# A change to a kernel

A Trainium2 kernel in raw Bass. Each change is traced through the code before it is run; then its result is given, and at the end why.

## The inputs

From the reference program:

~~~python
D_MODEL = 1024
BATCH = 1
SEQ = 256
DEPTH = 2
CTX_LEN = 256
GRID_W = 64
EPS = 1e-6
BR_WIDTH = D_MODEL // 2
N_BRANCH = 3
DA_SUB = 64
DA_VDIM = 2 * DA_SUB
DA_HEADS = BR_WIDTH // DA_VDIM
DA_QK = DA_HEADS * 2 * DA_SUB
BLOCK_Q = 128
ROPE_BASE = 10000.0
ROPE_NF = DA_SUB // 4
HY_WIDTH = BR_WIDTH
HY_SHORT = 3
HY_BANDS = 16
HY_EMB = 1 + 2 * HY_BANDS
HY_HIDDEN = 64
HY_TARGET = 1e-2
HY_FAST_DECAY = 0.3
HY_SLOW_DECAY = 1.5
HY_MIN_DECAY = math.log(HY_TARGET) / HY_SLOW_DECAY
HY_MAX_DECAY = math.log(HY_TARGET) / HY_FAST_DECAY
GM_WIDTH = BR_WIDTH
GM_GROUPS = 8
GM_CHUNK = 128
COL_K = 0
COL_V = COL_K + DA_QK
COL_Q = COL_V + BR_WIDTH
COL_GA = COL_Q + DA_QK
COL_HY = COL_GA + BR_WIDTH
COL_GB = COL_HY + 3 * HY_WIDTH
COL_GM = COL_GB + BR_WIDTH
COL_GC = COL_GM + 2 * GM_WIDTH
COL_MG = COL_GC + BR_WIDTH
COL_END = COL_MG + N_BRANCH * D_MODEL
DEPTH_2 = 1
HEAD_DIM = 64
ROPE_DIM = HEAD_DIM // 4
ROPE_THETA = 500000.0
NORM_EPS = 1e-6
ATTN_SCALE = HEAD_DIM ** -0.5
def setup_inputs(seed=0):
    out = dict(first_inputs(seed))
    for name, value in second_inputs(seed + 1).items():
        if name != "x":
            out[name + "_2"] = value
    return out
def setup_inputs(seed=0):
    import zlib
    import numpy as np
    out = dict(_drawn_inputs(seed))
    spreads = {}
    factors = {'ada_b': 2.77,
     'da_lambda': 6.628,
     'da_subln': 5.5,
     'hy_short_b': 3.892,
     'gm_ln_g': 8.0,
     'gm_ln_b': 8.0,
     'gm_bs': 3.044,
     'nsa_q_gain_2': 6.534,
     'nsa_kc_gain_2': 8.0,
     'nsa_ks_gain_2': 8.0,
     'nsa_kw_gain_2': 8.0,
     'nsa_pe_k_2': 8.0,
     'nsa_pe_v_2': 3.997,
     'moba_q_gain_2': 6.482,
     'moba_k_gain_2': 7.4,
     'g_ple_2': 3.849}
    for name, (base, spread) in spreads.items():
        noise = np.random.default_rng([zlib.crc32(name.encode()), seed]).standard_normal(out[name].shape)
        drawn = base * np.exp(spread * noise) if base else spread * noise
        out[name] = __import__('jax').numpy.asarray(drawn.astype(out[name].dtype))
    for name, factor in factors.items():
        out[name] = (out[name] * factor).astype(out[name].dtype)
    return out
~~~

## The kernel

This version passes the check below. Parts that the changes do not touch are left out, as marked.

~~~python
import math
import numpy as np
import concourse.bass as bass
from concourse import mybir
F32 = mybir.dt.float32
F32R = mybir.dt.float32r
I32 = mybir.dt.int32
ACT = mybir.ActivationFunctionType
ALU = mybir.AluOpType
AXX = mybir.AxisListType.X
P = 128
D = 1024
KT = D // P
TOK = 256
ALL = 2 * TOK
BR = 512
BT = BR // P
HEADS = 4
DEPTH = 2
EPS = 1e-6
RAW = 4
SPLIT = 4
AHEAD = 2
# ... lines 24 to 27 left out
EARLY_SEL = 10
KEPT_SEL = 6
# ... lines 30 to 35 stand in the diff
FT = D_FF // P
NCMP = 15
# ... lines 38 to 50 left out
QUAD = [(0, 0), (0, 1), (1, 0), (1, 1), (0, 2), (1, 2), (2, 0), (2, 1), (2, 2), (0, 3), (1, 3), (2, 3), (3, 0), (3, 1), (3, 2), (3, 3)] + \
# ... lines 52 to 54 left out
    for _ in range(3):
        scale = 2.0 ** (8 - math.ceil(math.log2(rest)))
        part = math.floor(rest * scale) / scale
# ... lines 58 to 67 left out
        self.t, self.kind, self.l, self.j, self.n, self.use = t, kind, l, j, n, use
def plan():
    tiles, extra, uses = [], {}, 0
    def add(kind, l, j, n, banks):
        nonlocal uses
        tiles.append(Tile(len(tiles), kind, l, j, n, uses))
        uses += banks
    def ada_part(l, g, qs):
# ... lines 76 to 78 left out
                tiles[-1].use = next(T.use for T in reversed(tiles) if T.kind == "ada" and T.j == (g, 0))
        if qs[-1] == 3:
            nonlocal uses
            extra["ada", l, g] = uses
            uses += 1
# ... lines 84 to 92 stand in the diff
        for g in range(4):
            tiles[-1 - g].use = tiles[-1].use
# ... lines 95 to 101 stand in the diff
                add(kind, l, j, n if kind == "q" else ALL, 1)
        rows("v", l, 4, ALL)
# ... lines 104 to 176 left out
    return tiles, extra
POOLED = ("x0", ("out", 0), ("out", 1), "g_ffn")
# ... lines 179 to 184 stand in the diff
        self.tiles, self.extra = plan()
        self.first = {}
        for T in self.tiles:
            self.first.setdefault((T.kind, T.l), T.t)
        self.sems, self.count, self.table, self.dry = {}, {}, {}, True
        self.memory()
        M, G = self.M, self.G
# ... lines 192 to 196 left out
    def mark(self, sem, *key):
        self.count[sem] = self.count.get(sem, 0) + 1
        if self.dry:
            assert key not in self.table, key
            self.table[key] = (sem, self.count[sem])
            return None, 1
        assert self.table[key] == (sem, self.count[sem]), key
        return self.sems[sem], 1
    def at(self, *key):
        if self.dry:
            return None, 0
        sem, value = self.table[key]
        return self.sems[sem], value
    def landing(self, name):
        if self.dry:
            assert name not in self.table
            self.table[name] = 16
            return None, 16
        return self.sems["in_" + name], 16
    def landed(self, name):
        if self.dry:
            return None, 0
        return self.sems["in_" + name], self.table[name]
    def also(self, *key):
# ... lines 221 to 231 stand in the diff
        nc, sb = self.nc, self.sb
        self.G = [nc.alloc_psum_tensor(f"gemm_bank{i}", [P, 512], F32) for i in range(4)]
        self.M = [nc.alloc_psum_tensor(f"misc_bank{i}", [P, 512], F32) for i in range(4)]
        self.raw = sb("raw", [P, RAW, 1024])
        self.whi = sb("whi", [P, SPLIT, 1024], F32R)
        self.wlo = sb("wlo", [P, SPLIT, 1024], F32R)
        self.x = sb("x", [P, KT, ALL])
        at = nc.sbuf_base
        self.hhi = sb("hhi", [P, KT, ALL], F32R)
        self.branch_out = nc.alloc_sbuf_tensor_at("branch_out", [P, KT, ALL], F32, offset=at)
        self.hlo = sb("hlo", [P, KT, ALL], F32R)
        at = nc.sbuf_base
        self.arena = sb("arena", [P, 24, ALL])
        self.arena_r = nc.alloc_sbuf_tensor_at("arena_r", [P, 24, ALL], F32R, offset=at)
        at = nc.sbuf_base
        self.y = sb("y", [P, 12, ALL])
        self.y_r = nc.alloc_sbuf_tensor_at("y_r", [P, 12, ALL], F32R, offset=at)
        self.tmp = sb("tmp", [P, 5, ALL])
        self.shared = sb("shared", [P, 2048])
        self.stat = sb("stat", [P, 40])
        self.sq_sum = sb("sq_sum", [P, ALL])
        self.hy_rs = sb("hy_rs", [P, BT])
        self.cond_w = sb("cond_w", [P, KT, 32])
# ... lines 255 to 261 stand in the diff
        self.cmp_xl = sb("cmp_xl", [P, 16, 2 * NCMP], F32R)
        self.cmp_hid = sb("cmp_hid", [P, 2, 2 * NCMP])
# ... lines 264 to 267 left out
        self.const_a = sb("const_a", [P, sum(c for _, _, c in CONST_A)])
        self.const_b = sb("const_b", [P, sum(c for _, _, c in CONST_B)])
        self.c = {}
        for whole, parts in ((self.const_0, CONST_0), (self.const_a, CONST_A), (self.const_b, CONST_B)):
            at = 0
            for name, rows, cols in parts:
                self.c[name] = whole[0:rows, at:at + cols]
                at += cols
# ... lines 276 to 282 stand in the diff
        self.dft = self.shared[:, 0:512].rearrange("p (a n) -> p a n", a=2)
# ... lines 284 to 330 left out
    def pe_bank(self, use):
        if use >= 4:
            self.pe.wait_ge(*self.at("evac", use - 4))
        return self.G[use % 4]
# ... lines 335 to 337 left out
            self.pe.wait_ge(*self.at("tile_lo", T.t))
# ... lines 339 to 347 left out
            self.pe.wait_ge(*self.at("tile_lo", T.t))
# ... lines 349 to 355 left out
    def pe_feature(self, T, bank, hi, lo, begun=None, col=0):
        at = TOK if T.kind in ("ffg", "ffu") else 0
        h_hi, h_lo = (self.mh, self.ml) if T.kind == "wout" else (self.hhi, self.hlo)
# ... lines 359 to 367 left out
    def pe_tiles(self, n):
        for _ in range(n):
            self.pe_tile(self.tiles[self.pe_next])
            self.pe_next += 1
    def pe_tile(self, T):
# ... lines 373 to 375 left out
        kind, j = T.kind, T.j
        if kind == "ada":
            pe.wait_ge(*self.raw_landed(T.t))
        else:
            pe.wait_ge(*self.at("tile_lo", T.t))
        if kind == "ada":
# ... lines 382 to 392 stand in the diff
            m = self.pe_feature(T, self.G[j % 2], hi, lo)
        elif kind in ("k", "q", "hy", "gu", "gate", "esel", "zc", "head", "wout", "wout2", "ffu", "pgate"):
# ... lines 395 to 398 left out
        elif kind in ("v", "gv", "vm", "vsg"):
# ... lines 400 to 443 left out
                pe.wait_ge(*self.at("evac", self.tiles[T.t - 1].use))
# ... lines 445 to 448 left out
        elif kind == "pproj":
            if j == 0:
                pe.wait_ge(*self.at("ple_lo"))
            for o in range(4):
                if j == 0:
                    pe.wait_ge(*self.at("down_r", 4 + o))
                for k in range(2):
                    c = slice((o * 2 + k) * P, (o * 2 + k + 1) * P)
                    t = slice(k * TOK, (k + 1) * TOK)
# ... lines 458 to 469 stand in the diff
        if T.j == 2:
            self.pe.wait_ge(*self.at("rstd", "g_ffn"))
        return self.M[T.use % 4]
    def pe_sum(self, stage, k, n, first=None, last=None):
        if stage in POOLED:
            if k == KT - 1:
                self.pe_pooled(stage, n)
            return
        first, last = k == 0 if first is None else first, k == KT - 1 if last is None else last
        self.pe.wait_ge(*self.at("sq", stage, k))
        self.pe.matmul(self.sum_bank.get(stage, self.M[0])[:, 0:n], self.c["mean_all"], self.tmp[:, k % 2, 0:n], start=first, stop=last).then_inc(*self.mark("pe_sum", "summed", stage, k))
    def pe_pooled(self, stage, n):
        bank = self.sum_bank.get(stage, self.M[0])[:, 0:n]
# ... lines 483 to 486 left out
    def hid(self, l):
        return self.tmp[0:64, 3, 0:TOK] if l else self.y[0:64, 0, 0:TOK]
    def pe_hidden(self, l, s):
        pe, c = self.pe, self.c
        hid = self.hid(l)
        if s:
            pe.wait_ge(*self.at("hid", l, 0))
        pe.matmul(self.M[1][0:64, 0:TOK], c[f"hy_w{s + 1}{l}"], hid if s else c["hy_z"], start=True, stop=True).then_inc(*self.mark("pe_filter", "hid_mm", l, s))
    def pe_taps(self, l):
        pe, hid = self.pe, self.hid(l)
        pe.wait_ge(*self.at("hid", l, 1))
        pe.wait_ge(*self.landed(f"hy_w3{l}"))
        for part in range(2):
# ... lines 500 to 508 left out
    def pe_tap_norm(self, l):
        pe, sq = self.pe, self.tap_rows(l)[1][:, 0, :]
# ... lines 511 to 523 left out
        for part in range(2):
# ... lines 525 to 528 left out
    def pe_front(self):
        pe = self.pe
# ... lines 531 to 550 stand in the diff
                pe.wait_ge(*self.at("tile_lo", T.t))
                self.pe_bank(T.use)
            if k == n:
                pe.wait_ge(*self.at("h", T.l, k))
                n += 1
# ... lines 556 to 562 stand in the diff
        self.pe.wait_ge(*self.at("sq", ("res", 0, s), k))
        self.pe.matmul(self.M[0][:, self.half(s)], self.c["mean_all"], self.tmp[:, k % 2, self.half(s)], start=(k == 0), stop=(k == KT - 1)).then_inc(*self.mark("pe_sum", "summed", ("res", 0, s), k))
    def pe_cross_queries(self, tiles):
        n = 0
        for step, (i, k) in enumerate(QUAD):
            T = tiles[i]
            if k == 0:
                self.pe.wait_ge(*self.at("tile_lo", T.t))
# ... lines 571 to 581 left out
            self.pe.wait_ge(*self.at("tile_lo", T.t))
# ... lines 583 to 615 left out
            pe.wait_ge(*self.at("evac", self.tiles[self.first[kind, l]].use + j % 4))
# ... lines 617 to 666 left out
                    pe.wait_ge(*self.at("evac", self.tiles[self.first["v", l]].use + 3))
# ... lines 668 to 793 left out
        for _ in range(count):
# ... lines 795 to 828 left out
        tiles = ((j, 6), (j, 7), (8 + j, 12 + j))
        for first, second in ((2, 0), (0, 1), (1, 2)) if i else ((0, 0), (1, 1), (2, 2)):
# ... lines 831 to 854 left out
        pe, mm, bank, n = self.pe, self.pe.matmul, self.pair_banks[p % 2][0], i + 1
# ... lines 856 to 862 left out
        for kind in range(2):
# ... lines 864 to 924 left out
        pe.wait_ge(*self.at("evac", self.tiles[self.first["vsg", 2]].use + 1))
# ... lines 926 to 964 left out
        self.pe_next = 0
# ... lines 966 to 974 left out
    def act_root(self, stage, n):
        self.act.wait_ge(*self.at("summed", stage, KT - 1))
        self.act.activation(self.tmp[:, 2, 0:n], self.sum_bank.get(stage, self.M[0])[:, 0:n], ACT.Sqrt, bias=self.c["eps"]).then_inc(*self.mark("act_root", "root", stage))
    def act_hi(self):
        t, act = self.act_next, self.act
        if t < len(self.tiles) and self.tiles[t].kind != "ada":
# ... lines 981 to 987 stand in the diff
            if split:
                self.act_hi()
            self.act_tile(self.tiles[self.act_done])
            self.act_done += 1
    def act_tile(self, T):
        act, kind, l, j, n = self.act, T.kind, T.l, T.j, T.n
        b = self.G[T.use % 4]
        if kind == "ada":
# ... lines 996 to 1005 stand in the diff
            act.activation(dst, b[:, 0:n], ACT.Copy).then_inc(*self.mark("act_evac", "evac", T.use))
        elif kind in ("v", "gv", "vm", "vsg"):
            if j == 3:
                act.wait_ge(*self.at("used", T.t))
# ... lines 1010 to 1098 left out
    def act_hidden(self, l, s):
        self.act.wait_ge(*self.at("hid_arg", l, s))
        self.act.activation(self.hid(l), self.tmp[0:64, 3, TOK:ALL], ACT.Sin).then_inc(*self.mark("act_filter", "hid", l, s))
    def act_tap_sq(self, l):
        act, (taps, sq, _) = self.act, self.tap_rows(l)
# ... lines 1104 to 1106 left out
    def act_tap_root(self, l):
        self.act.wait_ge(*self.at("tap_norm", l))
        self.act.activation(self.hy_rs[:], self.M[l][:, 0:BT], ACT.Sqrt, bias=self.c["zero"]).then_inc(*self.mark("act_filter", "tap_root", l))
    def act_kern(self, l, part):
        self.act.wait_ge(*self.at("spec_mm", l, 2 * part + 1))
        self.act.activation(self.odd[:, part, :], self.spec_bank(l, 2 * part + 1)[:, :], ACT.Copy).then_inc(*self.mark("act_filter", "kern_odd", l, part))
        if l and part == 1:
# ... lines 1114 to 1136 stand in the diff
        self.act_tiles(3)
        self.act_tap_sq(0)
# ... lines 1139 to 1141 left out
        for part in range(2):
# ... lines 1143 to 1201 left out
    def act_gmlp(self, l):
# ... lines 1203 to 1207 left out
        act.activation(roots, moments[:, :, 1], ACT.Sqrt, bias=self.c["eps"]).then_inc(*self.mark("act_gmlp", "ln_root", l))
        for t in range(ntt - 1):
            self.act_tiles(LN_FILL[l][t])
# ... lines 1211 to 1235 stand in the diff
            c = slice(s * TOK, (s + 1) * TOK)
            m = act.activation(t[:, c], self.arena[:, 12 + k, c], ACT.Identity, scale=self.modA[:, k, s:s + 1], bias=self.mods[0][:, k, s:s + 1])
        m.then_inc(*self.mark("act_h", "h_sum", 0, k))
# ... lines 1239 to 1275 left out
    def act_block1(self, l):
        act, n = self.act, TOK if l else ALL
        if l:
            self.act_tiles(1, split=False)
            self.act_tiles(4)
            for i in range(2):
                act.wait_ge(*self.at("trig_arg", i))
# ... lines 1283 to 1290 stand in the diff
            self.act_tiles(1)
        self.act_attention(l)
# ... lines 1293 to 1297 left out
        act.wait_ge(*self.at("evac", self.tiles[self.act_done - 1].use))
# ... lines 1299 to 1322 left out
    def act_cmp_turn(self, which):
        use = self.extra["turn", which]
        self.act.wait_ge(*self.at("cmp_turned", which))
        hid, to = self.G[use % 4][:, 0:4 * NCMP].rearrange("p (o n) -> p o n", o=2), self.cmp_hid[:]
        if which == "v":
            hid, to = hid.unsqueeze(2).broadcast_to([P, 2, 4, 2 * NCMP]), self.cmp_every
        self.act.activation(to, hid, ACT.Copy, scale=0.5).then_inc(*self.mark("act_evac", "evac", use))
# ... lines 1330 to 1357 left out
        act.wait_ge(*self.at("evac", self.tiles[self.act_done - 1].use))
        self.act_pair("k", 4)
        self.act_tiles(3 + 4)
        act.wait_ge(*self.at("used", self.tiles[self.act_done - 1].t))
# ... lines 1362 to 1407 left out
    def scalar_program(self):
        act, ins = self.act, self.ins
# ... lines 1410 to 1420 left out
    def own(self, ins):
        self.dve_steps += 1
        ins.then_inc(*self.mark("dve_own", "own", self.dve_steps))
        self.dve.wait_ge(*self.at("own", self.dve_steps))
    def dve_rstd(self, stage, n):
        self.dve.wait_ge(*self.at("root", stage))
        self.dve.reciprocal(self.tmp[:, 2, 0:n], self.tmp[:, 2, 0:n]).then_inc(*self.mark("dve_rstd", "rstd", stage))
        self.dve.wait_ge(*self.at("rstd", stage))
    def dve_lo(self):
# ... lines 1430 to 1436 stand in the diff
            if split:
                self.dve_lo()
            self.dve_tile(self.tiles[self.dve_done])
            self.dve_done += 1
    def dve_tile(self, T):
        dve, kind, l, j, n = self.dve, T.kind, T.l, T.j, T.n
# ... lines 1443 to 1449 left out
            dve.scalar_tensor_tensor(o3[:, :, 0:TOK - 1], b3[:, :, 1:TOK], sw[:, j, 2:3], o3[:, :, 0:TOK - 1], ALU.mult, ALU.add).then_inc(*self.mark("dve_evac", "evac", T.use))
# ... lines 1451 to 1456 left out
            dve.scalar_tensor_tensor(self.arena_r[:, slot + 4, 0:n], th, 0.5, self.arena_r[:, slot, 0:n].bitcast(F32), ALU.mult, ALU.subtract).then_inc(*self.mark("dve_evac", "evac", T.use))
            self.also("gated", l, j)
        elif kind == "sel":
            br, pair, o = j
            th, acc = self.tmp[:, T.use % 2, 0:n], self.y[:, 2 * pair + o, 0:n]
            dve.wait_ge(*self.at("sel_tanh", T.use))
            if br == 0:
                dve.scalar_tensor_tensor(acc, th, 1.0, b[:, 0:n], ALU.add, ALU.mult).then_inc(*self.mark("dve_evac", "evac", T.use))
            else:
                self.own(dve.scalar_tensor_tensor(th, th, 1.0, b[:, 0:n], ALU.add, ALU.mult))
                dve.tensor_tensor(acc, acc, th, ALU.add).then_inc(*self.mark("dve_evac", "evac", T.use))
            if br == 2 and 2 * pair + o:
                self.dve_merged(l, 2 * pair + o - 1, n)
        elif kind == "term" and l and 4 * j[0] + j[1] < KEPT_SEL:
            dve.wait_ge(*self.at("used", T.t))
            for o in range(2):
                k = 2 * j[1] + o
                acc, th, term = self.y[:, k, 0:n], self.kept(KT * j[0] + k), self.G[(T.use + o) % 4][:, 0:n]
                if j[0] == 0:
                    dve.scalar_tensor_tensor(acc, th, 1.0, term, ALU.add, ALU.mult).then_inc(*self.mark("dve_evac", "evac", T.use + o))
                else:
                    self.own(dve.scalar_tensor_tensor(th, th, 1.0, term, ALU.add, ALU.mult))
                    dve.tensor_tensor(acc, acc, th, ALU.add).then_inc(*self.mark("dve_evac", "evac", T.use + o))
# ... lines 1480 to 1491 left out
                dve.scalar_tensor_tensor(dst, self.bsel[br * 8 + k], 1.0, self.G[(T.use + o) % 4][:, 0:TOK], ALU.add, ALU.mult).then_inc(*self.mark("dve_evac", "evac", T.use + o))
# ... lines 1493 to 1498 left out
                    dve.scalar_tensor_tensor(self.hlo[:, k, 0:TOK], self.acc2[:, k, :], 0.5, self.hhi[:, k, 0:TOK].bitcast(F32), ALU.mult, ALU.subtract).then_inc(*self.mark("dve_half", "merged", 2, k))
        elif kind == "wout2":
            dve.wait_ge(*self.at("used", T.t))
            dve.tensor_tensor(self.x[:, j, 0:TOK], self.x[:, j, 0:TOK], b[:, 0:TOK], ALU.add).then_inc(*self.mark("dve_evac", "evac", T.use))
# ... lines 1503 to 1514 left out
            dve.tensor_tensor(th, th, b[:, 0:TOK], ALU.mult).then_inc(*self.mark("dve_evac", "evac", T.use))
# ... lines 1516 to 1522 left out
            dve.tensor_tensor(self.y[:, j, 0:TOK], b[:, 0:TOK], self.tmp[:, 2, 0:TOK], ALU.mult).then_inc(*self.mark("dve_evac", "evac", T.use))
# ... lines 1524 to 1527 left out
        self.dve.scalar_tensor_tensor(self.ml[:, k, 0:n], self.y[:, k, 0:n], 0.5, self.mh[:, k, 0:n].bitcast(F32), ALU.mult, ALU.subtract).then_inc(*self.mark("dve_half", "merged", l, k))
# ... lines 1529 to 1533 left out
    def dve_ffn_lo(self, f):
        th = self.tmp[:, self.tiles[self.first["ffu", 2] + 2 * f].use % 2, TOK:ALL]
        self.dve.wait_ge(*self.at("ffn_hi", f))
        self.dve.scalar_tensor_tensor(self.al[:, f, :], th, 0.5, self.ah[:, f, :].bitcast(F32), ALU.mult, ALU.subtract).then_inc(*self.mark("dve_half", "ffn_lo", f))
    def dve_half(self, gain, k, at):
# ... lines 1539 to 1548 stand in the diff
        self.own(v.tensor_scalar(k, k, MAGIC, None, ALU.add))
        self.own(v.tensor_scalar(k, k, MAGIC, None, ALU.subtract))
# ... lines 1551 to 1558 left out
    def dve_hidden(self, l, s):
        v, c = self.dve, self.c
        arg, k = self.tmp[0:64, 3, TOK:ALL], self.tmp[0:64, 4, 0:TOK]
        v.wait_ge(*self.at("hid_mm", l, s))
        self.own(v.tensor_scalar(arg, self.M[1][0:64, 0:TOK], c[f"hy_b{s + 1}{l}"], c[f"hy_freq{l}"][:, s:s + 1], ALU.add, ALU.mult))
        self.dve_sine(arg, k).then_inc(*self.mark("dve_filter", "hid_arg", l, s))
# ... lines 1565 to 1574 left out
    def dve_tap_add(self, l):
        v, sq = self.dve, self.tap_rows(l)[1]
# ... lines 1577 to 1583 left out
        v, (a, _, sd) = self.dve, self.tap_rows(l)
# ... lines 1585 to 1587 left out
    def dve_kern(self, l):
        v = self.dve
        for part, k in enumerate((self.kre, self.kim)):
# ... lines 1591 to 1595 left out
                m = v.scalar_tensor_tensor(k[:, 1, :], even, -1.0, odd, ALU.mult, ALU.add)
# ... lines 1597 to 1627 stand in the diff
        self.dve_taps(0)
# ... lines 1629 to 1708 left out
        v.wait_ge(*self.at("evac", self.tiles[self.first["hy", l] + 11].use))
# ... lines 1710 to 1758 left out
    def dve_gmlp(self, l):
        v, st, ntt, early = self.dve, self.stat, 2 if l else 4, 1 if l else 2
        moments, roots = self.ln_moments(ntt)
        for t in range(ntt):
            v.wait_ge(*self.at("evac", self.tiles[self.first["gv", l]].use + t))
            raw = st[:, (8, 32)[t % 2]:(14, 38)[t % 2]]
# ... lines 1765 to 1773 left out
        for _ in range(early):
# ... lines 1775 to 1788 left out
    def dve_lambda(self, l):
        v = self.dve
        for j in range(2):
            m = v.tensor_tensor(self.lam_t[:, j, :], self.lambdas[:, l, 2 * j, :], self.lambdas[:, l, 2 * j + 1, :], ALU.mult)
        self.own(m)
        self.own(v.tensor_reduce(self.lam_e[l][:, 0:2], self.lam_t[:], AXX, ALU.add))
        v.tensor_scalar(self.subg[l][:], self.c[f"subln{l}"], 0.2 + 0.6 * math.exp(-0.3 * l), None, ALU.mult).then_inc(*self.mark("dve_mod", "lam_sum", l))
    def both(self, name, n):
        return self.c[name].unsqueeze(2).broadcast_to([P, n, 2])
    def dve_mod(self, l):
        v, mod, b = self.dve, self.mods[l], self.both(f"ada_b{l}", 24)
# ... lines 1800 to 1839 stand in the diff
        for k in range(KT + 1):
            if k < KT:
                t = self.tmp[:, slots[k % 4], 0:TOK]
                v.scalar_tensor_tensor(t, self.x[:, k, 0:TOK], self.c[gain][:, k:k + 1], self.tmp[:, 2, 0:TOK], ALU.mult, ALU.mult).then_inc(*self.mark("dve_h", "hn_sum", gain, k))
# ... lines 1844 to 1846 left out
                v.tensor_tensor(self.hlo[:, q, 0:TOK], self.tmp[:, slots[q % 4], 0:TOK], self.hhi[:, q, 0:TOK].bitcast(F32), ALU.subtract).then_inc(*self.mark("dve_half", "hn", gain, q))
# ... lines 1848 to 1856 left out
        v.tensor_tensor(x, x, out, ALU.add).then_inc(*self.mark("dve_x", "x_new", 0, s, k))
    def dve_cross_h(self, s):
        v, c, mod = self.dve, self.half(s), self.mods[1]
        for k in range(KT + 1):
            if k < KT:
                v.scalar_tensor_tensor(self.tmp[:, (0, 1, 3, 4)[k % 4], c], self.x[:, k, c], self.modA[:, k, s:s + 1], self.tmp[:, 2, c], ALU.mult, ALU.mult).then_inc(*self.mark("dve_h", "h_sum", 1, s, k))
# ... lines 1863 to 1865 left out
                v.scalar_tensor_tensor(self.hlo[:, q, c], self.tmp[:, (0, 1, 3, 4)[q % 4], c], mod[:, q, s:s + 1], self.hhi[:, q, c].bitcast(F32), ALU.add, ALU.subtract).then_inc(*self.mark("dve_half", "h", 1, s, q))
# ... lines 1867 to 1884 left out
    def dve_block1(self, l):
        v, n = self.dve, TOK if l else ALL
        if l:
            self.dve_tiles(6, split=False)
            self.dve_tiles(2)
            self.dve_trig(0, 0)
# ... lines 1891 to 1897 stand in the diff
            self.dve_tiles(2)
        for r, (a, b) in enumerate(ROPE):
# ... lines 1900 to 2120 left out
    def pool_sums(self, stage, n):
        pool, acc = self.pool, self.sq_sum[:, 0:n]
        pool.wait_ge(*self.at("sq", stage, 0))
        for k in range(1, KT - 1):
            pool.wait_ge(*self.at("sq", stage, k))
            if k > 1:
                pool.wait_ge(*self.at("pooled", stage, k - 1))
            pool.tensor_tensor(acc, self.tmp[:, 0, 0:n] if k == 1 else acc, self.tmp[:, k % 2, 0:n], ALU.add).then_inc(*self.mark("pool_sum", "pooled", stage, k))
    def pool_filter(self, l):
        self.pool.dma_start(self.hy_w3, self.ins[f"hy_w3{l}"]).then_inc(*self.landing(f"hy_w3{l}"))
# ... lines 2131 to 2137 stand in the diff
                self.pool_filter(0)
                pool.dma_start(self.const_b[:, FILTER_COLS:], ins["const_b"][:, FILTER_COLS:]).then_inc(*self.landing("const_b"))
                pool.dma_start(self.dft, ins["dft"]).then_inc(*self.landing("dft"))
                pool.dma_start(self.idft, ins["idft"]).then_inc(*self.landing("idft"))
# ... lines 2142 to 2154 left out
        pool.dma_start(self.cv_w2, ins["cv_w2"]).then_inc(*self.landing("cv_w2"))
        pool.dma_start(self.ple, ins["ple"]).then_inc(*self.landing("ple"))
        self.pool_sums("g_ffn", TOK)
    def sync_program(self):
# ... lines 2159 to 2168 stand in the diff
        for g in range(3):
            sp.wait_ge(*self.landed(f"out{g}"))
# ... lines 2171 to 2176 left out
def program(nc, ins, out):
# ... lines 2178 to 2181 left out
    for name in list(k.count) + ["in_" + n for n in k.table if isinstance(n, str)] + [f"raw{r}" for r in range(RAW)]:
        k.sems[name] = nc.alloc_semaphore(name)
# ... lines 2184 to 2196 left out
def _layout(i):
# ... lines 2198 to 2205 left out
    def ada(l, a, b):
        tiles.append(i["ada_w"][l].reshape(4, 2, P, 6, BR).transpose(3, 0, 2, 1, 4)[a:b].reshape(-1, P, 1024))
# ... lines 2208 to 2214 stand in the diff
        hy = _columns(w[:, 2048:3584])
        if l == 0:
# ... lines 2217 to 2230 left out
        if l == 0:
            at = len(tiles)
            ada(1, 2, 4)
            both = tiles.pop(at)
# ... lines 2235 to 2242 left out
        if l == 0:
            at = len(tiles)
            ada(1, 4, 6)
            both, done = tiles.pop(at), 0
# ... lines 2247 to 2366 left out
~~~

## The check

Each version is built for the chip and then run in the instruction-level simulator with its race detector on. The run must end, and the outputs must be finite and agree with the reference within bounds. A version can fail by a data race, a semaphore race, a deadlock, NaN or inf, wrong values, a read of memory that it has not written, or a refusal by the build. The simulator fills memory that was never written with NaN and refuses most reads of bytes that still belong to an earlier tile. The race detector takes semaphore waits and drains, with what follows from them, as order. Queue order serves between TensorE's matmuls and transposes, except in the row-tile case below; on another engine it does not order a compute instruction's write after an earlier compute instruction's read, whatever the distance. It also counts as data races, when nothing orders them, two engines on one PSUM bank and 32-partition quadrant, reads included; two matmuls from different row tiles of one tiling mode into one bank and quadrant; and two Pool instructions in which different Q7 cores both read or both write the same 16 partitions, the cores being counted from each operand's start partition. A wait on an engine's compute instruction covers its earlier compute instructions. Most reads of SBUF or PSUM bytes last written under another tensor's name are refused, padding included.

## Change 1, to the kernel above

~~~diff
--- before.py
+++ after.py
@@ -30,6 +30,11 @@
 CROSS_SUMS = (18, 20, 22, 24, 25, 27, 29, 31)
 CROSS_SQ = ((0, 1, 2, 3, 4), (5,), (6, 7), ())
 CROSS_KEYS = ((0, 0), (1, 0), (2, 0), (0, 1), (1, 1), (3, 0), (2, 1), (3, 1))
+FRONT_ADA = (0, 2, 1, 3)
+ASIDE = ((0, 1), (0, 3))
+QUAD_ADA, QUAD_TURN, QUAD_HIDDEN = (2, 5, 8, 11), (7, 13), 4
+FRONT = 4 * len(FRONT_ADA)
+LANDINGS = 8
 WOUT_ADA = {0: (4, (0, 1)), 1: (4, (2, 3)), 3: (5, (0, 1)), 4: (5, (2, 3))}
 ROPE = ((0, 3), (3, 6), (6, 8))
 D_FF = 2816
@@ -84,9 +89,10 @@
     def ada(l, g):
         nonlocal uses
         for q in range(4):
-            add("ada", l, (g, q), 0, 1 if q == 3 else 0)
-        extra["ada", l, g] = uses
-        uses += 1
+            add("ada", l, (g, q), 0, 1 if q == 3 and (l, g) not in ASIDE else 0)
+        if (l, g) not in ASIDE:
+            extra["ada", l, g] = uses
+            uses += 1
     def rows(kind, l, ntt, n):
         for g in range(4):
             add(kind, l, g, n, ntt if g == 3 else 0)
@@ -95,7 +101,7 @@
     for l in range(DEPTH):
         n = ALL if l == 0 else TOK
         if l == 0:
-            for g in range(4):
+            for g in FRONT_ADA:
                 ada(0, g)
         for kind in ("q", "k") if l else ("k", "q"):
             for j in range(4):
@@ -179,6 +185,7 @@
 class Kernel:
     SLOTS = [0, 1, 2, 3, 6, 7] + list(range(8, 16))
     SPREAD = (4, 5, 10, 11, 12, 13)
+    FRONT_GROUPS = tuple((0, g) for g in FRONT_ADA)
     LATE_ADA = ((0, 4), (0, 5), (1, 0), (1, 1))
     def __init__(self, nc, ins, out):
         self.nc, self.ins, self.out = nc, ins, out
@@ -221,11 +228,20 @@
         if self.dry:
             self.table[key] = list(self.table.values())[-1]
     def raw_sem(self, t):
+        if t < FRONT:
+            return self.landing(f"ada{t}")
         return (None, 16) if self.dry else (self.sems[f"raw{t % RAW}"], 16)
     def raw_landed(self, t):
+        if t < FRONT:
+            return self.landed(f"ada{t}")
         if self.dry:
             return None, 0
-        return self.sems[f"raw{t % RAW}"], 16 * (t // RAW + 1)
+        return self.sems[f"raw{t % RAW}"], 16 * ((t - FRONT) // RAW + 1)
+    def raw_tile(self, t):
+        if t >= FRONT:
+            return self.raw[:, t % RAW, :]
+        row = (0, 2, 4, 6, 8, 10, 20, 22)[t % LANDINGS]
+        return self.arena[:, row:row + 2, :].rearrange("p a n -> p (a n)")
     def sb(self, name, shape, dt=F32):
         return self.nc.alloc_sbuf_tensor(name, shape, dt)
     def memory(self):
@@ -255,7 +271,7 @@
         self.mods = [sb(f"mod{l}", [P, 24, 2]) for l in range(DEPTH)]
         self.modA = sb("modA", [P, KT, 2])
         self.subg = [sb(f"sub_gain{l}", [P, 1]) for l in range(DEPTH)]
-        self.lam_t = self.tmp[:, 2, 0:128].rearrange("p (j d) -> p j d", j=2)
+        self.lam_t = self.y[:, 1, 0:128].rearrange("p (j d) -> p j d", j=2)
         self.lam_e = [sb(f"lam_e{l}", [P, 4]) for l in range(DEPTH)]
         self.pos = sb("pos", [P, TOK], I32)
         self.cmp_xh = sb("cmp_xh", [P, 16, 2 * NCMP], F32R)
@@ -276,7 +292,7 @@
         self.ident = self.c["ident"]
         self.cond = self.c["cond"].rearrange("p (k s) -> p k s", s=32)
         self.rope = self.c["rope"].rearrange("p (a t) -> p a t", a=2)
-        self.rows = self.c["lambda"]
+        self.late_rows, self.front_rows = self.c["lambda"], self.y[:, 2, :]
         self.lambdas = self.c["lambda"].rearrange("p (l j d) -> p l j d", l=DEPTH, j=4)
         self.sw = [self.c[f"hy_sw{l}"].rearrange("p (m j) -> p m j", j=4) for l in range(DEPTH)]
         self.cmp_add = self.c["cmp_add"].rearrange("p (i n) -> p i n", i=2)
@@ -382,11 +398,15 @@
             g, q = j
             if T.t == 0:
                 pe.wait_ge(*self.at("cond_silu"))
-            if q == 0:
+            raw, bank = self.raw_tile(T.t), self.ada_bank(T)
+            if q == 0 and (T.l, g) in ASIDE:
+                if (T.l, g) == ASIDE[1]:
+                    pe.wait_ge(*self.at("rows", *ASIDE[0]))
+            elif q == 0:
                 self.pe_bank(T.use)
             for kk in range(2):
                 c = 32 * ((2 * q + kk) % 4)
-                m = pe.matmul(self.G[T.use % 4][c:c + 32, :], self.cond_w[:, 2 * q + kk, :], self.raw[:, T.t % RAW, kk * BR:(kk + 1) * BR], start=(q < 2), stop=(q >= 2), tile_position=(0, c))
+                m = pe.matmul(bank[c:c + 32, :], self.cond_w[:, 2 * q + kk, :], raw[:, kk * BR:(kk + 1) * BR], start=(q < 2), stop=(q >= 2), tile_position=(0, c))
         elif kind == "bgate":
             if j >= 2:
                 pe.wait_ge(*self.at("evac", T.use - 2))
@@ -458,12 +478,19 @@
                     m = self.three(self.M[o][:, j * TOK:(j + 1) * TOK], hi[:, c], lo[:, c], self.ph[:, t], self.pl[:, t], k == 0, k == 1)
         m.then_inc(*self.mark("tile_used", "used", T.t))
     def pe_turn(self, l, g):
-        pe = self.pe
-        b = self.pe_bank(self.extra["ada", l, g])
+        pe, rows = self.pe, self.rows(l, g)
+        if (l, g) in ASIDE:
+            b = self.M[3]
+            if (l, g) == ASIDE[1]:
+                pe.wait_ge(*self.at("turned", *ASIDE[0]))
+        else:
+            b = self.pe_bank(self.extra["ada", l, g])
         pe.wait_ge(*self.at("rows", l, g))
         for i in range(4):
-            m = pe.transpose(b[:, i * P:(i + 1) * P], self.rows[:, i * P:(i + 1) * P], self.ident)
+            m = pe.transpose(b[:, i * P:(i + 1) * P], rows[:, i * P:(i + 1) * P], self.ident)
         m.then_inc(*self.mark("pe_turn", "ada_turn", l, g))
+    def ada_bank(self, T):
+        return self.M[2] if (T.l, T.j[0]) in ASIDE else self.G[T.use % 4]
     def pe_ff_gate(self, T):
         if T.use >= 4:
             self.pe.wait_ge(*self.at("evac", T.use - 4))
@@ -531,20 +558,16 @@
         pe.wait_ge(*self.landed("const_h"))
         self.pe_hidden(0, 0)
         self.pe_tiles(4)
-        self.pe_hidden(0, 1)
         pe.wait_ge(*self.landed("const_a"))
-        self.pe_tiles(2)
+        self.pe_tiles(1)
+        self.pe_sum("x0", KT - 1, ALL)
         self.pe_turn(0, 0)
-        self.pe_sum("x0", KT - 1, ALL)
-        self.pe_tiles(4)
-        self.pe_turn(0, 1)
-        self.pe_tiles(4)
+        self.pe_tiles(3)
         self.pe_turn(0, 2)
-        self.pe_tiles(2)
-        self.pe_turn(0, 3)
     def pe_quad(self):
-        pe, tiles, n = self.pe, self.tiles[self.pe_next:self.pe_next + 4], 0
-        for i, k in QUAD:
+        pe, n = self.pe, 0
+        tiles = self.tiles[FRONT:FRONT + 4]
+        for step, (i, k) in enumerate(QUAD):
             T = tiles[i]
             s, c = T.t % SPLIT, slice(k * P, (k + 1) * P)
             if k == 0:
@@ -556,7 +579,16 @@
             m = self.three(self.G[T.use % 4][:, 0:T.n], self.whi[:, s, c], self.wlo[:, s, c], self.hhi[:, k, 0:T.n], self.hlo[:, k, 0:T.n], k == 0, k == KT - 1)
             if k == KT - 1:
                 m.then_inc(*self.mark("tile_used", "used", T.t))
-                self.pe_next += 1
+            if step in QUAD_ADA:
+                self.pe_tiles(2)
+            elif step == QUAD_HIDDEN:
+                self.pe_hidden(0, 1)
+            elif step in QUAD_TURN:
+                self.pe_turn(*ASIDE[QUAD_TURN.index(step)])
+        assert self.pe_next == FRONT
+        self.pe_next += 4
+    def rows(self, l, g):
+        return self.front_rows if (l, g) in self.FRONT_GROUPS else self.late_rows
     def half(self, s):
         return slice(s * TOK, (s + 1) * TOK)
     def pe_cross_sum(self, s, k):
@@ -981,7 +1013,7 @@
             act.wait_ge(*self.raw_landed(t))
             if t >= SPLIT:
                 act.wait_ge(*self.at("used", t - SPLIT))
-            act.activation(self.whi[:, t % SPLIT, :], self.raw[:, t % RAW, :], ACT.Copy).then_inc(*self.mark("tile_hi", "tile_hi", t))
+            act.activation(self.whi[:, t % SPLIT, :], self.raw_tile(t), ACT.Copy).then_inc(*self.mark("tile_hi", "tile_hi", t))
         self.act_next += 1
     def act_tiles(self, n, split=True):
         for _ in range(n):
@@ -996,10 +1028,18 @@
             g, q = j
             if q == 3:
                 act.wait_ge(*self.at("used", T.t))
-                if (l, g) != (0, 0):
+                if (l, g) == self.LATE_ADA[0]:
+                    act.wait_ge(*self.at("lam_sum", DEPTH - 1))
+                elif T.t >= FRONT:
                     act.wait_ge(*self.at("ada_turn", l if g else 0, g - 1 if g else 5))
-                act.activation(self.rows[:], b[:, :], ACT.Copy).then_inc(*self.mark("act_evac", "evac", T.use))
-                self.also("rows", l, g)
+                elif g != FRONT_ADA[0]:
+                    act.wait_ge(*self.at("ada_turn", 0, FRONT_ADA[FRONT_ADA.index(g) - 1]))
+                m = act.activation(self.rows(l, g), self.ada_bank(T)[:, :], ACT.Copy)
+                if (l, g) in ASIDE:
+                    m.then_inc(*self.mark("act_rows", "rows", l, g))
+                else:
+                    m.then_inc(*self.mark("act_evac", "evac", T.use))
+                    self.also("rows", l, g)
         elif kind in ("k", "q", "zc"):
             act.wait_ge(*self.at("used", T.t))
             dst = {"k": self.K, "q": self.Q}[kind][:, j, 0:n] if kind != "zc" else self.Z[:, 4 + j, :]
@@ -1114,23 +1154,18 @@
             self.also("evac", self.extra["spec", 1])
     def act_front(self):
         act = self.act
+        act.wait_ge(*self.landed("const_a"))
+        act.activation(self.stat[:, 38:39], self.c["eps"], ACT.Sqrt, bias=self.c["zero"])
         act.wait_ge(*self.landed("x"))
         act.wait_ge(*self.landed("ctx"))
         act.wait_ge(*self.at("cond_silu"))
         for k in range(KT):
-            if k == 4:
-                self.act_hidden(0, 0)
-            if k == 6:
-                act.wait_ge(*self.at("lam_sum", DEPTH - 1))
-                self.act_tiles(4, split=False)
             self.act_sq("x0", k, ALL, self.x[:, k, :]).then_inc(*self.mark("act_sq", "sq", "x0", k))
+        self.act_tiles(4, split=False)
         self.act_root("x0", ALL)
-        self.act_hidden(0, 1)
-        self.act_tiles(8, split=False)
-        for l in range(DEPTH):
-            act.activation(self.lam_e[l][:, 0:2], self.lam_e[l][:, 0:2], ACT.Exp).then_inc(*self.mark("act_mod", "lam_exp", l))
+        self.act_hidden(0, 0)
         self.act_tiles(4, split=False)
-        for _ in range(AHEAD + 16):
+        for _ in range(AHEAD + FRONT):
             self.act_hi()
     def act_first(self):
         self.act_tiles(1, split=False)
@@ -1211,25 +1246,26 @@
         if l == 0:
             self.act_tiles(1, split=False)
         self.act_tiles(LN_FILL[l][-1] - (l == 0))
-    def act_h(self, l):
+    def act_h(self):
         for k in range(KT):
-            if l == 0 and k % 2:
+            if k == KT // 2:
+                self.act_tiles(4, split=False)
+                self.act_hidden(0, 1)
+                for l in range(DEPTH):
+                    self.act.wait_ge(*self.at("lam_sum", l))
+                    self.act.activation(self.lam_e[l][:, 0:2], self.lam_e[l][:, 0:2], ACT.Exp).then_inc(*self.mark("act_mod", "lam_exp", l))
+                self.act_tiles(4, split=False)
+            if k % 2:
                 self.act_h_sum(k)
-            self.act.wait_ge(*self.at("h_sum", l, k))
+            self.act.wait_ge(*self.at("h_sum", 0, k))
             t = self.tmp[:, (0, 1, 3, 4)[k % 4], :]
-            if l == 0:
-                m = self.act.activation(self.hhi[:, k, :], t, ACT.Copy)
-            else:
-                for s in range(2):
-                    c = slice(s * TOK, (s + 1) * TOK)
-                    m = self.act.activation(self.hhi[:, k, c], t[:, c], ACT.Identity, bias=self.mods[l][:, k, s:s + 1])
-            m.then_inc(*self.mark("act_half", "h_hi", l, k))
-            if l == 0 and k in (1, 2):
+            self.act.activation(self.hhi[:, k, :], t, ACT.Copy).then_inc(*self.mark("act_half", "h_hi", 0, k))
+            if k in (1, 2):
                 self.act_hi()
     def act_h_sum(self, k):
         act, t = self.act, self.tmp[:, (0, 1, 3, 4)[k % 4], :]
         act.wait_ge(*self.at("normed", k))
-        act.wait_ge(*self.at("mod", 0))
+        act.wait_ge(*self.at("mod" if k >= KT // 2 else "mod_begun", 0))
         if k >= 4:
             act.wait_ge(*self.at("h", 0, k - 4))
         for s in range(2):
@@ -1283,8 +1319,8 @@
                 act.activation((self.cos, self.sin)[i], self.tmp[:, 3, 0:TOK], ACT.Sin).then_inc(*self.mark("act_filter", "trig", i))
                 self.act_tiles(1 if i else 2)
         else:
-            act.wait_ge(*self.at("mod", l))
-            self.act_h(l)
+            act.wait_ge(*self.at("mod_begun", 0))
+            self.act_h()
             self.act_first()
             self.act_tiles(4)
         if l == 0:
@@ -1430,7 +1466,7 @@
         t, dve = self.dve_next, self.dve
         if t < len(self.tiles) and self.tiles[t].kind != "ada":
             dve.wait_ge(*self.at("tile_hi", t))
-            dve.tensor_tensor(self.wlo[:, t % SPLIT, :], self.raw[:, t % RAW, :], self.whi[:, t % SPLIT, :].bitcast(F32), ALU.subtract).then_inc(*self.mark("tile_lo", "tile_lo", t))
+            dve.tensor_tensor(self.wlo[:, t % SPLIT, :], self.raw_tile(t), self.whi[:, t % SPLIT, :].bitcast(F32), ALU.subtract).then_inc(*self.mark("tile_lo", "tile_lo", t))
         self.dve_next += 1
     def dve_tiles(self, n, split=True):
         for _ in range(n):
@@ -1539,10 +1575,15 @@
         self.dve.wait_ge(*self.at("hn_hi", gain, k))
         self.dve.scalar_tensor_tensor(self.hlo[:, k, at:at + TOK], self.x[:, k, 0:TOK], self.c[gain][:, k:k + 1], self.hhi[:, k, at:at + TOK].bitcast(F32), ALU.mult, ALU.subtract).then_inc(*self.mark("dve_half", "hn", gain, k))
     def dve_turned(self, l, g):
-        use = self.extra["ada", l, g]
+        aside = (l, g) in ASIDE
+        bank = self.M[3] if aside else self.G[self.extra["ada", l, g] % 4]
         self.dve.wait_ge(*self.at("ada_turn", l, g))
-        strips = self.G[use % 4][:, :].rearrange("p (m q s) -> p m s q", m=4, q=4)[:, :, 0:2, :]
-        self.dve.tensor_reduce(self.mods[l][:, 4 * g:4 * g + 4, :], strips, AXX, ALU.add).then_inc(*self.mark("dve_evac", "evac", use))
+        strips = bank[:, :].rearrange("p (m q s) -> p m s q", m=4, q=4)[:, :, 0:2, :]
+        m = self.dve.tensor_reduce(self.mods[l][:, 4 * g:4 * g + 4, :], strips, AXX, ALU.add)
+        if aside:
+            m.then_inc(*self.mark("dve_turned", "turned", l, g))
+        else:
+            m.then_inc(*self.mark("dve_evac", "evac", self.extra["ada", l, g]))
     def dve_turns(self, arg, k, stage, shift=0.0):
         v = self.dve
         self.own(v.tensor_scalar(k, arg, 1.0 / (TWO_PI * stage), shift / TWO_PI, ALU.mult, ALU.add))
@@ -1597,31 +1638,37 @@
             else:
                 m = v.tensor_tensor(k[:, 1, :], even, odd, ALU.subtract)
             m.then_inc(*self.mark("dve_filter", "kern", l, part))
+    def dve_sums(self, stage, n):
+        v, acc = self.dve, self.sq_sum[:, 0:n]
+        v.wait_ge(*self.at("sq", stage, 0))
+        for k in range(1, KT - 1):
+            v.wait_ge(*self.at("sq", stage, k))
+            if k > 1:
+                v.wait_ge(*self.at("pooled", stage, k - 1))
+            v.tensor_tensor(acc, self.tmp[:, 0, 0:n] if k == 1 else acc, self.tmp[:, k % 2, 0:n], ALU.add).then_inc(*self.mark("dve_sum", "pooled", stage, k))
+    def dve_normed(self, a, b):
+        for k in range(a, b):
+            self.dve.tensor_tensor(self.arena[:, 12 + k, :], self.x[:, k, :], self.tmp[:, 2, :], ALU.mult).then_inc(*self.mark("dve_x", "normed", k))
     def dve_front(self):
         v = self.dve
         self.dve_hidden(0, 0)
-        v.wait_ge(*self.landed("const_a"))
-        for l in range(DEPTH):
-            self.dve_lambda(l)
-        self.dve_hidden(0, 1)
+        self.dve_sums("x0", ALL)
         self.dve_turned(0, 0)
         self.dve_rstd("x0", ALL)
-        self.dve_turned(0, 1)
         v.wait_ge(*self.landed("x"))
         v.wait_ge(*self.landed("ctx"))
-        for k in range(KT):
-            v.tensor_tensor(self.arena[:, 12 + k, :], self.x[:, k, :], self.tmp[:, 2, :], ALU.mult).then_inc(*self.mark("dve_x", "normed", k))
+        self.dve_normed(0, 2)
+        self.dve_tiles(FRONT, split=False)
         self.dve_turned(0, 2)
+        self.dve_mod_half(0)
+        self.dve_next = FRONT
+    def dve_lambdas(self):
+        v = self.dve
         for l in range(DEPTH):
             v.wait_ge(*self.at("lam_exp", l))
             e = self.lam_e[l]
             self.own(v.tensor_tensor(e[:, 2:3], e[:, 1:2], e[:, 0:1], ALU.subtract))
             v.tensor_scalar(e[:, 3:4], e[:, 2:3], -(0.8 - 0.6 * math.exp(-0.3 * l)), None, ALU.add).then_inc(*self.mark("dve_mod", "lam", l))
-        self.dve_tiles(16, split=False)
-        self.dve_turned(0, 3)
-        self.dve_mod(0)
-        for _ in range(1 + 16):
-            self.dve_lo()
     def dve_first(self):
         self.dve_tiles(2, split=False)
         self.dve_tiles(1)
@@ -1800,40 +1847,62 @@
         v.wait_ge(*self.at("evac", self.extra["ada", l, 3]))
         self.own(v.tensor_tensor(mod[:, 0:16, :], mod[:, 0:16, :], b[:, 0:16, :], ALU.add))
         v.scalar_tensor_tensor(self.modA[:], mod[:, 8:16, :], 1.0, self.both(f"norm_pre{l}", 8), ALU.add, ALU.mult).then_inc(*self.mark("dve_mod", "mod", l))
+    def dve_mod_half(self, part):
+        v, mod = self.dve, self.mods[0]
+        half = slice(4 * part, 4 * part + 4)
+        shift_scale = mod[:, 0:16, :].rearrange("p (a k) s -> p a k s", a=2)[:, :, half, :]
+        bias = self.c["ada_b0"][:, 0:16].rearrange("p (a k) -> p a k", a=2)[:, :, half].unsqueeze(3).broadcast_to([P, 2, 4, 2])
+        for g in (part, 2 + part):
+            v.wait_ge(*(self.at("turned", 0, g) if (0, g) in ASIDE else self.at("evac", self.extra["ada", 0, g])))
+        self.own(v.tensor_tensor(shift_scale, shift_scale, bias, ALU.add))
+        gain = self.both("norm_pre0", 8)[:, half, :]
+        v.scalar_tensor_tensor(self.modA[:, half, :], mod[:, 8 + 4 * part:12 + 4 * part, :], 1.0, gain, ALU.add, ALU.mult).then_inc(*self.mark("dve_mod", "mod" if part else "mod_begun", 0))
     def dve_mod_gate(self, l):
         v, mod, b = self.dve, self.mods[l], self.both(f"ada_b{l}", 24)
         v.wait_ge(*self.at("evac", self.extra["ada", l, 5]))
         self.own(v.tensor_tensor(mod[:, 16:24, :], mod[:, 16:24, :], b[:, 16:24, :], ALU.add))
         v.tensor_tensor(mod[:, 16:24, :], mod[:, 16:24, :], self.both(f"norm_post{l}", 8), ALU.mult).then_inc(*self.mark("dve_mod", "mod_gate", l))
-    def dve_h(self, l):
-        v, mod, A = self.dve, self.mods[l], self.modA
-        v.wait_ge(*self.at("mod", l))
-        if l == 0:
-            v.wait_ge(*self.at("normed", KT - 1))
-        slots = (0, 1, 3, 4)
-        for k in range(KT + 1):
-            if k < KT and (l or k % 2 == 0):
-                t = self.tmp[:, slots[k % 4], :]
-                for s in range(2):
-                    c = slice(s * TOK, (s + 1) * TOK)
-                    if l == 0:
-                        m = v.tensor_scalar(t[:, c], self.arena[:, 12 + k, c], A[:, k, s:s + 1], mod[:, k, s:s + 1], ALU.mult, ALU.add)
-                    else:
-                        m = v.scalar_tensor_tensor(t[:, c], self.x[:, k, c], A[:, k, s:s + 1], self.tmp[:, 2, c], ALU.mult, ALU.mult)
-                m.then_inc(*self.mark("dve_h", "h_sum", l, k))
-            if k:
-                q = k - 1
-                t = self.tmp[:, slots[q % 4], :]
-                v.wait_ge(*self.at("h_hi", l, q))
-                if l == 0:
-                    m = v.tensor_tensor(self.hlo[:, q, :], t, self.hhi[:, q, :].bitcast(F32), ALU.subtract)
-                else:
-                    for s in range(2):
-                        c = slice(s * TOK, (s + 1) * TOK)
-                        m = v.scalar_tensor_tensor(self.hlo[:, q, c], t[:, c], mod[:, q, s:s + 1], self.hhi[:, q, c].bitcast(F32), ALU.add, ALU.subtract)
-                m.then_inc(*self.mark("dve_half", "h", l, q))
-                if l == 0 and q in (1, 2, 3):
-                    self.dve_lo()
+    def dve_h_sum(self, k):
+        v, mod, A, t = self.dve, self.mods[0], self.modA, self.tmp[:, (0, 1, 3, 4)[k % 4], :]
+        v.wait_ge(*self.at("mod" if k >= KT // 2 else "mod_begun", 0))
+        v.wait_ge(*self.at("normed", k))
+        for s in range(2):
+            c = slice(s * TOK, (s + 1) * TOK)
+            m = v.tensor_scalar(t[:, c], self.arena[:, 12 + k, c], A[:, k, s:s + 1], mod[:, k, s:s + 1], ALU.mult, ALU.add)
+        m.then_inc(*self.mark("dve_h", "h_sum", 0, k))
+    def dve_h_lo(self, k):
+        v = self.dve
+        v.wait_ge(*self.at("h_hi", 0, k))
+        v.tensor_tensor(self.hlo[:, k, :], self.tmp[:, (0, 1, 3, 4)[k % 4], :], self.hhi[:, k, :].bitcast(F32), ALU.subtract).then_inc(*self.mark("dve_half", "h", 0, k))
+    def dve_h(self):
+        v = self.dve
+        self.dve_h_sum(0)
+        self.dve_lo()
+        self.dve_h_lo(0)
+        self.dve_normed(2, 3)
+        self.dve_h_sum(2)
+        self.dve_h_lo(1)
+        self.dve_lo()
+        self.dve_normed(3, 4)
+        self.dve_h_lo(2)
+        self.dve_lo()
+        self.dve_h_lo(3)
+        self.dve_lo()
+        self.dve_normed(4, 8)
+        self.dve_hidden(0, 1)
+        v.wait_ge(*self.landed("const_a"))
+        for l in range(DEPTH):
+            self.dve_lambda(l)
+        self.dve_turned(0, 1)
+        self.dve_turned(0, 3)
+        self.dve_mod_half(1)
+        self.dve_h_sum(4)
+        self.dve_h_lo(4)
+        v.wait_ge(*self.at("hid", 0, 1))
+        self.dve_h_sum(6)
+        for k in range(5, KT):
+            self.dve_h_lo(k)
+        self.dve_lambdas()
     def dve_hn(self, gain):
         v, slots = self.dve, (0, 1, 3, 4)
         self.dve_rstd({"g_mix": ("res", 1)}.get(gain, gain), TOK)
@@ -1891,7 +1960,7 @@
             self.dve_tiles(1)
             self.dve_trig(0, 1)
         else:
-            self.dve_h(l)
+            self.dve_h()
             self.dve_first()
             self.dve_tiles(2)
             self.dve_kern(0)
@@ -2131,7 +2200,6 @@
         self.pool.dma_start(self.decay, self.ins["hy_decay"]).then_inc(*self.landing(f"hy_decay{l}"))
     def gpsimd_program(self):
         pool, ins = self.pool, self.ins
-        self.pool_sums("x0", ALL)
         for l in range(DEPTH):
             if l == 0:
                 pool.wait_ge(*self.at("mod", 0))
@@ -2159,10 +2227,13 @@
         sp = self.sp
         sp.dma_start(self.x[:, :, 0:TOK], self.ins["x"]).then_inc(*self.landing("x"))
         sp.dma_start(self.x[:, :, TOK:ALL], self.ins["ctx"]).then_inc(*self.landing("ctx"))
-        for T in self.tiles:
-            if T.t >= RAW:
-                sp.wait_ge(*self.at("used" if self.tiles[T.t - RAW].kind == "ada" else "tile_lo", T.t - RAW))
-            sp.dma_start(self.raw[:, T.t % RAW, :], self.ins["stream"][T.t]).then_inc(*self.raw_sem(T.t))
+        first, second = FRONT - LANDINGS, FRONT + RAW
+        for t in [*range(first), *range(FRONT, second), *range(first, FRONT), *range(second, len(self.tiles))]:
+            if first <= t < FRONT:
+                sp.wait_ge(*self.at("used", t - LANDINGS))
+            elif t >= second:
+                sp.wait_ge(*self.at("used" if self.tiles[t - RAW].kind == "ada" else "tile_lo", t - RAW))
+            sp.dma_start(self.raw_tile(t), self.ins["stream"][t]).then_inc(*self.raw_sem(t))
         for g, (a, b) in enumerate(((0, 4), (4, 7), (7, 8))):
             sp.wait_ge(*self.at("out", b - 1))
             sp.dma_start(self.out[:, a:b, :], self.x[:, a:b, 0:TOK]).then_inc(*self.landing(f"out{g}"))
@@ -2208,7 +2279,8 @@
     for l in range(DEPTH):
         w = i["w_in"][l]
         if l == 0:
-            ada(0, 0, 4)
+            for g in FRONT_ADA:
+                ada(0, g, g + 1)
         for c in (1024, 0) if l else (0, 1024):
             tiles.append(_columns(w[:, c:c + 512]))
         tiles.append(_rows(w[:, 512:1024]))
~~~

### Trace

1. The diff in order.
- Constants: `FRONT_ADA=(0,2,1,3)`, `ASIDE=((0,1),(0,3))`, `FRONT=16`, `LANDINGS=8`, and the quad step tables.
- `plan`: the aside groups take no bank uses, and the groups are reordered.
- `raw_sem`, `raw_landed`, `raw_tile`: tiles 0 to 15 land in arena rows with one semaphore each. Later tiles use `raw`, with counts offset by `FRONT`.
- `lam_t` moves to `y[:,1]`. The front rows move to `y[:,2,:]`.
- `pe_tile`, `pe_turn`: aside groups use `M[2]` and `M[3]`.
- `pe_front`: of the ada tiles and turns, only tiles 0 to 7 and two turns remain.
- `pe_quad`: tiles 8 to 15, the second hidden matmul and two turns are interleaved.
- ACT: `act_hi` reads `raw_tile`. The rows waits, `act_front` and `act_h` are reordered.
- DVE: `dve_lo`, `dve_turned`, `dve_sums` (from Pool), `dve_front`, `dve_h` and `dve_mod_half` change.
- Pool loses `pool_sums("x0")`. SP changes its load order. `_layout` reorders the stream.

2. Uses in `plan`. Group 0 has use 0 and extra 1. Group 2 has use 2 and extra 3. Groups 1 and 3 add 0, so the next tiles of kind `k` take uses 4 to 7. `pe_bank(4..7)` waits for evac 0..3: rows (0,0), turned (0,0), rows (0,2), turned (0,2). All four are marked under the non-aside branches. `extra["ada",0,1]` and `extra["ada",0,3]` are absent; `dve_mod_half` takes `turned` for those groups, so no printed line looks up the missing keys.

3. Landing places. Rows 0,2,4,6,8,10,20,22 are two 512-column rows each, or 1024 floats, which matches a tile. `normed` writes rows 12 to 19, disjoint from them. Tile 8 reuses row 0 after `used` of tile 0, by `sp.wait_ge(*self.at("used", t - LANDINGS))`. Tile 16 has raw slot 0 and value `16*((16-16)//4+1)=16`; tile 20 has 32. The SP order 0..7, 16..19, 8..15, 20.. matches these values.

4. SP progress. Tiles 0 to 7 and 16 to 19 have no wait. Tile 8 waits for `used` of 0, which PE posts in `pe_front`. Nothing holds there.

5. ACT front against PE front. ACT squares x0, and `dve_sums` pools with waits on `sq` after `dve_hidden(0,0)`. ACT evacuates tiles 0 to 3 on `used` 3. PE then runs tile 4 and the pooled sum, and `act_root` follows. `pe_turn(0,0)` waits for rows (0,0). ACT's next four tiles need `used` 7 and `ada_turn(0,0)`; PE supplies both. `pe_turn(0,2)` needs rows (0,2), which ACT then writes. `dve_turned(0,2)` and `dve_mod_half(0)` follow. No cycle so far. At its end `pe_next` is 8, which agrees with `assert self.pe_next == FRONT` after four insertions of two tiles in the quad.

6. The end of `act_front` is `for _ in range(AHEAD + FRONT): self.act_hi()`, 18 calls. Calls for t = 0 to 15 meet kind `ada` and emit nothing. The call for t = 16 emits, in order, `act.wait_ge(*self.raw_landed(t))`, then `if t >= SPLIT: act.wait_ge(*self.at("used", t - SPLIT))`, then the copy into `whi`. `SPLIT` is 4, so ACT waits for `used` of tile 12 before `tile_hi` 16. For t = 17 it waits for tile 13.

7. Where does PE post `used` of tile 12? After `pe_front` the marks on `tile_used` number 8, tiles 0 to 7. In `pe_quad` the insertion is `if step in QUAD_ADA: self.pe_tiles(2)` with steps 2, 5, 8, 11. Step 2 gives tiles 8 and 9, step 5 gives 10 and 11, step 8 gives 12 and 13, step 11 gives 14 and 15. No tile of the quad ends before step 16, since k = 7 lies in the later part of `QUAD`. So tile 12 carries the thirteenth increment of `tile_used`, issued after quad step 8.

8. Can PE reach step 8 without `tile_hi` 16? Quad step 0 is (0,0), with `T = tiles[0]`, which is `self.tiles[FRONT]`, tile 16. At `k == 0` it executes `pe.wait_ge(*self.at("tile_lo", T.t))`. `tile_lo` 16 comes only from `dve_lo`, which begins with `dve.wait_ge(*self.at("tile_hi", t))` for t = 16. `tile_hi` 16 comes only from the ACT copy behind the wait of step 6. Each key may be marked once (`assert key not in self.table`), so no other producer exists.

9. The loop therefore reads as follows. PE stands at quad step 0 for `tile_lo` 16. DVE stands in `dve_h` at its first `dve_lo` for `tile_hi` 16. ACT stands at `act_hi` for the thirteenth `tile_used`. PE has posted eight. Could the count be smaller than thirteen? `mark` numbers increments in PE's own emission order and re-asserts that on the second pass, so the value is 13. Could the unseen dispatch lines run the ada tiles earlier? The assert in `pe_quad` fixes that exactly eight tiles precede it. Before the change, `pe_front` ran all 16 tiles (4+2+4+4+2) before the quad, so the same wait on 12 was satisfied.

10. Remaining places. `M[3]` is rewritten by turn (0,3) after a wait on `turned` (0,1). `M[2]` is restarted after rows (0,1). Both turns (steps 7 and 13) precede the k = 4 steps, which need `mod`. The hidden matmul at step 4 waits for `hid` (0,0), posted by ACT earlier. `lam_t` in `y[:,1]` is apart from `hid` in `y[:,0]` and the rows in `y[:,2]`. `front_rows` is rewritten only after the preceding turn. These orders are consistent, and none of the second-half code is reached.

11. Is anything met before the stall? Up to it, accesses to `tmp`, `M[0]`, `M[1]` and G are behind `sq`, `pooled`, `hid_mm`, `used` and `rows` waits. The new operands are fp32 in SBUF or PSUM on DVE, ACT and PE, which the Trainium skill's PSUM page allows. No printed line shows a race or refusal first. The stall is a cycle of three engines on every schedule, so the forecast is a deadlock.

Verdict before the run: it deadlocks (chance of passing: 4 in 100).

### Result

The version deadlocked.

~~~text
DeadlockException: Deadlock detected!
simulate(): machine quiescent with 9 timeline(s) still parked — deadlock:
  Core 0: DVE waits for ACT, ACT waits for PE, PE waits for DVE.
  Core 0: DVE is stuck at I-11868 (TensorTensor, kernel.py:1469): tile_hi (Sem116) is 0 and must be >= 1. ACT I-9495 (Activation, kernel.py:1016) would add 1, but ACT is stuck at it; 315 more instructions would add to it.
  Core 0: ACT is stuck at I-9495 (Activation, kernel.py:1016): tile_used (Sem101) is 8 and must be >= 13. PE I-111 (Matmult, kernel.py:409) would add 1, but comes 12 instructions after I-96, where PE is stuck; 355 more instructions would add to it.
  Core 0: PE is stuck at I-96 (EventSemaphore, just before kernel.py:344): tile_lo (Sem140) is 0 and must be >= 1. DVE I-11868 (TensorTensor, kernel.py:1469) would add 1, but DVE is stuck at it; 315 more instructions would add to it.
  Core 0: PL is stuck at I-14722 (DMACopy, kernel.py:2199): dve_mod (Sem133) is 2 and must be >= 5. DVE I-11917 (TensorScalarPtr, kernel.py:1842) would add 1, but comes 29 instructions after I-11868, where DVE is stuck; 7 more instructions would add to it.
  Core 0: SP is stuck at I-14831 (DMACopy, kernel.py:2236): tile_lo (Sem140) is 0 and must be >= 1. DVE I-11868 (TensorTensor, kernel.py:1469) would add 1, but DVE is stuck at it; 315 more instructions would add to it.
~~~

## Trying a fix

Steps 6 to 9 found this fault. The message's `tile_used` 8 against 13 is the wait on tile 12, and `tile_hi` and `tile_lo` at 0 are tile 16. Ada tiles never fill `whi`, so the reuse wait must begin at `FRONT + SPLIT`, where tile 20 follows tile 16.

~~~diff
--- before.py
+++ after.py
@@ -1012,5 +1012,5 @@
         if t < len(self.tiles) and self.tiles[t].kind != "ada":
             act.wait_ge(*self.raw_landed(t))
-            if t >= SPLIT:
+            if t >= FRONT + SPLIT:
                 act.wait_ge(*self.at("used", t - SPLIT))
             act.activation(self.whi[:, t % SPLIT, :], self.raw_tile(t), ACT.Copy).then_inc(*self.mark("tile_hi", "tile_hi", t))
~~~

Tiles 16 to 19 take four fresh slots of `whi` and `wlo`, so dropping their wait exposes no earlier reader. ACT can then split 16 and 17, DVE follows, and PE enters the quad. Both sides still stand at tile 20 after `act_h` and `dve_h`. The second half now runs for the first time; its scratch reuse in `tmp` and its two aside banks appear ordered, but left-out users of `y`, `arena`, `M[2]` and `M[3]` could hide a race. Chance of passing: 77 in 100.

The patched version passed the check.

The run confirms that `if t >= FRONT + SPLIT:` removes the ring and that the second half of the change then runs to its end with outputs in bounds; the patched version was not run on a chip. The patch cures the fault. It gives up only a wait that guarded nothing: tiles 16 to 19 are the first in their slots, and tile 20 still waits for tile 16. No printed line calls for the same mend elsewhere.

## Why change 1 failed

The deciding rule comes from the code and the message: each wait's only producer stands behind another wait of the ring, so no schedule can start it. In the kernel before the change the same wait stood, but `pe_front` ran all 16 `ada` tiles before the quad, so its count was always reached. A chip would hang too, since the cycle lies in the program's own semaphore waits.

The trace in hindsight. Steps 6 to 9 decided it, and they hold.

Step 5 rests partly on `pe_pooled`, most of whose body is left out; the failing run supports it, since PE had posted `used` for all eight tiles of `pe_front`. Step 10 lies beyond the stall in part: its account of the aside banks and later turns was not run in the failing version, and the patched version ran it and passed. Step 4 is borne out, as SP is parked at `tile_lo`, the wait before tile 20. The passing run showed no second fault behind the first.

To carry over. When tiles are moved from before a consumer loop into it, check every wait on those tiles, here the one that counts back by `t - SPLIT`. Its producer must not now stand behind a wait of the loop that can be met only after that wait has passed.
